# A change to a kernel

A Trainium2 kernel in raw Bass. Each change is traced through the code before it is run; then its result is given, and at the end why.

## The inputs

From the reference program:

~~~python
D_MODEL = 1024
BATCH = 1
SEQ = 128
DEPTH = 2
DEC_BATCH = 1
DEC_SEQ = 1024
PAST_LEN = 256
GRID_W = 64
D_HY = 512
HY_ORDER = 2
HY_EMB = 33
HY_FFN = 64
HY_FAST_DECAY = 0.3
HY_SLOW_DECAY = 1.5
HY_TARGET = 1e-2
AT_HEADS = 4
AT_DH = 64
AT_DV = 2 * AT_DH
D_AT = AT_HEADS * AT_DV
Q_BLOCK = 128
ROPE_BASE = 10000.0
D_PL = 512
POOL_WINDOWS = (2, 4, 8, 16)
POOL_GC = D_PL // 4
N_BRANCH = 3
NORM_EPS = 1e-6
IN_SPLITS = (3 * D_HY, D_HY, AT_HEADS * 2 * AT_DH, AT_HEADS * 2 * AT_DH, AT_HEADS * AT_DV, D_AT, D_PL, D_PL, N_BRANCH * D_MODEL)
D_IN = 3 * D_HY + D_HY + 2 * AT_HEADS * 2 * AT_DH + AT_HEADS * AT_DV + D_AT + 2 * D_PL + N_BRANCH * D_MODEL
kernel_name = "hybrid_hyena_diffattn_pool_dit_step"
F32 = jnp.float32
_drawn_inputs = setup_inputs
def setup_inputs(seed: int = 0) -> dict:
    key = jax.random.key(seed)
    ks = iter(jax.random.split(key, 40))
    def nrm(shape, s):
        return jax.random.normal(next(ks), shape, F32) * s
    D = D_MODEL
    return {
        'x_prompt': nrm((BATCH, SEQ, D), 1.0),
        'x_sample': nrm((DEC_BATCH, DEC_SEQ, D), 1.0),
        'cache_k': nrm((DEC_BATCH, DEPTH, PAST_LEN, AT_HEADS, 2, AT_DH), 1.0),
        'cache_v': nrm((DEC_BATCH, DEPTH, PAST_LEN, AT_HEADS, AT_DV), 1.0),
        'c': nrm((DEC_BATCH, D), 1.0),
        'c_ctx': nrm((D,), 1.0),
        'norm_g': 1.0 + nrm((DEPTH, D), 0.05),
        'w_ada': nrm((DEPTH, D, 3 * D), 0.5 * D ** -0.5),
        'b_ada': nrm((DEPTH, 3 * D), 0.02),
        'w_in': nrm((DEPTH, D, D_IN), D ** -0.5),
        'hy_conv_w': nrm((DEPTH, 3, 3 * D_HY), 0.5),
        'hy_conv_b': nrm((DEPTH, 3 * D_HY), 0.02),
        'hy_f_w1': nrm((DEPTH, HY_EMB, HY_FFN), HY_EMB ** -0.5),
        'hy_f_b1': nrm((DEPTH, HY_FFN), 0.1),
        'hy_f_w2': nrm((DEPTH, HY_FFN, HY_FFN), HY_FFN ** -0.5),
        'hy_f_b2': nrm((DEPTH, HY_FFN), 0.1),
        'hy_f_w3': nrm((DEPTH, HY_FFN, 2 * HY_ORDER * D_HY), HY_FFN ** -0.5),
        'hy_freq': 1.0 + nrm((DEPTH, 2, HY_FFN), 0.1),
        'hy_bias': nrm((DEPTH, HY_ORDER, D_HY), 0.5),
        'q_norm_g': 1.0 + nrm((DEPTH, AT_DH), 0.05),
        'k_norm_g': 1.0 + nrm((DEPTH, AT_DH), 0.05),
        'lam_q': nrm((DEPTH, 2, AT_DH), 0.1),
        'lam_k': nrm((DEPTH, 2, AT_DH), 0.1),
        'subln_g': 1.0 + nrm((DEPTH, AT_DV), 0.05),
        'pool_w': nrm((DEPTH, 4, POOL_GC, POOL_GC), POOL_GC ** -0.5),
        'pool_scale': 1.0 + nrm((DEPTH, D_PL), 0.1),
        'w_hy_o': nrm((DEPTH, D_HY, D), D_HY ** -0.5),
        'w_at_o': nrm((DEPTH, D_AT, D), D_AT ** -0.5),
        'w_pl_o': nrm((DEPTH, D_PL, D), D_PL ** -0.5),
        'w_out': nrm((DEPTH, D, D), D ** -0.5),
    }
def setup_inputs(seed=0):
    import zlib
    import numpy as np
    out = dict(_drawn_inputs(seed))
    spreads = {}
    factors = {'cache_k': 4.847,
     'cache_v': 4.224,
     'hy_conv_b': 31.905,
     'hy_f_w1': 9.304,
     'hy_f_b1': 24.27,
     'hy_f_w2': 9.015,
     'hy_f_b2': 23.571,
     'hy_f_w3': 10.3,
     'hy_freq': 23.27,
     'q_norm_g': 8.0,
     'lam_q': 8.0,
     'lam_k': 8.0,
     'subln_g': 8.0,
     'pool_scale': 3.858}
    for name, (base, spread) in spreads.items():
        noise = np.random.default_rng([zlib.crc32(name.encode()), seed]).standard_normal(out[name].shape)
        drawn = base * np.exp(spread * noise) if base else spread * noise
        out[name] = __import__('jax').numpy.asarray(drawn.astype(out[name].dtype))
    for name, factor in factors.items():
        out[name] = (out[name] * factor).astype(out[name].dtype)
    return out
~~~

## The kernel

This version passes the check below. Parts that the changes do not touch are left out, as marked.

~~~python
import math
from contextlib import ExitStack, contextmanager
import numpy as np
import concourse.bass as bass
from concourse import mybir
ALU = mybir.AluOpType
ACT = mybir.ActivationFunctionType
AX_X = mybir.AxisListType.X
F32 = mybir.dt.float32
F32R = mybir.dt.float32r
P = 128
D_MODEL = 1024
DEPTH = 2
TS = 1024
TP = 128
NT = TS + TP
PAST = 256
KD = D_MODEL // P
BR = 512
CT = BR // P
# ... lines 21 to 25 left out
FOLD = TS // 2
NK = FOLD // P
# ... lines 28 to 32 left out
QT = TS // P
# ... lines 34 to 46 left out
class Chain:
    def __init__(self, eng, sem):
        self.eng, self.sem, self.base, self.n = eng, sem, 0, 0
    def mark(self, ins):
        ins.then_inc(self.sem, 1)
        self.n += 1
    def settle(self):
        self.eng.wait_ge(self.sem, self.base + self.n)
# ... lines 55 to 64 left out
class Phase:
    def __init__(self, nc, ctx, name):
        self.nc, self.ctx, self.name, self.sems = nc, ctx, name, []
    def sb(self, name, shape, dt=F32):
        return self.ctx.enter_context(self.nc.sbuf_tensor(f"{self.name}_{name}", shape, dt))
    def sem(self, name):
# ... lines 71 to 76 left out
        ph = Phase(nc, ctx, name)
# ... lines 78 to 97 left out
def build(nc, A, O):
    with ExitStack() as top:
# ... lines 100 to 103 left out
        ps = top.enter_context(nc.psum_tensor("ps", [P, 8, 512], F32))
# ... lines 105 to 111 left out
        x_state = scratch("x_state", [DEPTH + 1, P, KD, NT])
# ... lines 113 to 116 left out
        H_dram = scratch("H_dram", [DEPTH, 2, 8, P, 3, BR])
        Hp_dram = scratch("Hp_dram", [DEPTH, 2, P, 3, BR])
        hinv = scratch("hinv", [DEPTH, 2, P, CT * 2])
        tables = scratch("tables", [32, 2, P, BR])
        split = scratch("split", [TILES_F, 2, P, NK, P])
        with phase(nc, "start") as ph:
            s_in = ph.sem("in")
# ... lines 124 to 129 left out
        modn = keep("modn", [P, 2 * KD, 2])
        cond_kept = scratch("cond_kept", [P, 2, D_MODEL])
        sums = keep("sums", [P, NT // P])
        filters(nc, A, ps, modn, cond_kept, ident, ones, sums, x_state, H_dram, Hp_dram, hinv, split)
        with nc.Fori(0, DEPTH) as l, nc.sbuf_tensor("low", [P, CT, NT], F32) as low, \
                nc.sbuf_tensor("aux", [P, 4 * WHY], F32) as aux:
            qraw, kraw = (aux[:, 2 * i * NT:2 * (i + 1) * NT].rearrange("p (c n) -> p c n", c=2) for i in range(2))
            fold = aux[:, 0:2 * CT * FOLD].rearrange("p (a c n) -> p a c n", a=2, c=CT)
            with ExitStack() as hctx:
                def sb(name, shape, dt=F32, ctx=hctx):
                    return ctx.enter_context(nc.sbuf_tensor(name, shape, dt))
# ... lines 141 to 165 left out
UNITS_F = 2 * DEPTH
TILES_F = 17
F_ORDER = tuple(range(8)) + (16,) + tuple(range(8, 16))
def reduce_and_sin(dve, chain, pre, ang, cyc, bias, freq):
    chain(dve.tensor_scalar(ang.rearrange("p (c n) -> p c n", c=3), pre, bias, freq, ALU.add, ALU.mult))
    chain(dve.tensor_scalar(cyc, ang, 1.0 / (2 * math.pi), ROUNDER, ALU.mult, ALU.add))
    chain(dve.tensor_scalar(cyc, cyc, ROUNDER, None, ALU.subtract))
    for part in (TWO_PI_A, TWO_PI_B, TWO_PI_C):
        chain(dve.scalar_tensor_tensor(out=ang, in0=cyc, scalar=-part, in1=ang, op0=ALU.mult, op1=ALU.add))
    return dve.tensor_scalar(ang, ang, PI_IN, -PI_IN, ALU.min, ALU.max)
def filters(nc, A, ps, modn, cond_kept, ident, ones, sums, x_state, H_dram, Hp_dram, hinv, split):
    NU, NS = UNITS_F, TILES_F
# ... lines 178 to 194 stand in the diff
        xh = ph.sb("xh", [P, 4, NK, BR], F32R)
        xl = ph.sb("xl", [P, 4, NK, BR], F32R)
        xp = ph.sb("xp", [P, 2, BR])
        w1, w2 = (xp[0:rows, i, 0:DEPTH * HY_FFN].rearrange("p (d n) -> p d n", d=DEPTH) for i, rows in enumerate((HY_EMB, P)))
        mid = ph.sb("mid", [1, BR])
        sgn = ph.sb("sgn", [1, P])
        draw = ph.sb("draw", [P, 2, NK, P])
        dh = ph.sb("dh", [P, 3, NK, P], F32R)
# ... lines 203 to 226 stand in the diff
            return n * NG + 3 * ct + f // 2
        def odd_group(n, ct, f):
            return n * NG + GA + 2 * ct + f // 2
        def group(n, ct, f):
            return odd_group(n, ct, f) if f in (1, 3) else even_group(n, ct, f)
        def folded(n, ct, f):
            return n * 4 * CT + (2 * CT if f in (1, 3) else 0) + 2 * ct + f // 2
# ... lines 234 to 236 left out
        def rows_of(t):
            if 8 <= t < 16:
                return tuple(range(NK))
            return (0, 1) if t in (0, 1, 2, 3, 16) else (2, 3)
# ... lines 241 to 244 left out
        with nc.Block() as block:
            @block.sync
            def _(sp):
# ... lines 248 to 257 left out
                def load_w3(n):
                    if n:
                        sp.wait_ge(S["w3l"], n)
                    for d in range(2):
                        sp.dma_start(w3[d * HY_FFN:(d + 1) * HY_FFN], A["w3"][n // 2, n % 2]).then_inc(S["w3"], 16)
                def load_decay(u):
                    if u >= 2:
                        sp.wait_ge(S["taps"], 2 * u - 2)
                    sp.dma_start(decay[:, u % 2], A["decay"][:, u % CT]).then_inc(s_dec[u % 2], 16)
                def load_parts(m):
                    t, b = F_ORDER[m % NS], m % 3
                    if m < 2 * NS:
                        sp.wait_ge(s_kept[(m - NS) % 3], 32 * ((m - NS) // 3) + 32)
                    if m - 3 < NS:
                        sp.wait_ge(s_kept[b], 32 * ((m - 3) // 3) + 32)
                    sp.wait_ge(S["H"], m - 2)
# ... lines 274 to 285 stand in the diff
                    t = F_ORDER[m % NS]
# ... lines 287 to 322 stand in the diff
                    for half in range(2):
                        sp.dma_start(hid[0][p][half * HY_FFN:(half + 1) * HY_FFN].bitcast(F32),
                                     hid[1][p][0:HY_FFN].bitcast(F32)).then_inc(S["dup"], 16)
                sp.wait_ge(S["dup"], 64)
# ... lines 327 to 378 stand in the diff
                def network(i):
                    if i == 0:
                        pe.wait_ge(S["net"], 112)
# ... lines 382 to 387 left out
                def squares_sum(k):
                    pe.wait_ge(S["xsq"], k + 1)
                    for i in range(NT // P):
# ... lines 391 to 404 stand in the diff
                        pe.wait_ge(S["w3l"], n + 1)
                        pe.wait_ge(S["ang"], 2)
                        if n:
                            pe.wait_ge(S["hpo"], n)
# ... lines 409 to 411 left out
                        for c in range(CT):
                            for i, x in enumerate(hid[n // 2]):
# ... lines 414 to 423 left out
                def turn(n, ct, f):
                    g = group(n, ct, f)
                    if f < 4:
                        pe.wait_ge(S["fold"], 2 * folded(n, ct, f) + 2)
# ... lines 428 to 434 left out
                    for q in range(4 if f < 4 else 3):
                        if f < 4:
                            src = fold[:, folded(n, ct, f) % 4, q * P:(q + 1) * P]
                        else:
                            src = (both[:, ct, 0, TS:NT], both[:, ct, 1, TS:NT], both[:, ct, 0, FOLD:FOLD + P])[q]
                        last = pe.transpose(bank[:, q * P:(q + 1) * P], src, ident[:])
                    last.then_inc(S["tr"], 1)
                def prompt_spectrum(n):
# ... lines 443 to 445 left out
                    for i, src in enumerate((0, 1, 0)):
                        last = pe.matmul(ps[:, 2 + i, :], dp[:, i, :], xp[:, src, :], start=True, stop=True)
                    last.then_inc(S["hpm"], 1)
                def spectrum(n, s):
# ... lines 450 to 456 stand in the diff
                        pe.wait_ge(S["dl"], m + 1)
                    else:
                        before = len(range(m % 3, NS, 3))
                        pe.wait_ge(s_spl[m % 3], 32 * (m // 3 + 1 - before))
                    if m >= 2:
                        pe.wait_ge(S["hout"], m - 1)
                    arr = ((0, 2), (1, 3))[8 <= t < 16][t % 2]
                    rows = rows_of(t)
                    mid_row = t in (0, 2, 16)
                    bank = ps[:, m % 2, :]
                    if mid_row:
                        pe.matmul(bank, sgn[:], mid[:], start=True, stop=False)
                    for k, row in enumerate(rows):
                        for i, (w, x) in enumerate(((dh, xh), (dh, xl), (dl, xh))):
# ... lines 471 to 475 left out
                for k in range(2):
                    squares_sum(k)
# ... lines 478 to 495 stand in the diff
                    for s in range(NS):
                        spectrum(n, s)
# ... lines 498 to 501 left out
                        if n + 1 < NU:
# ... lines 503 to 507 left out
            def _(dve):
# ... lines 509 to 524 left out
                def decayed(n, ct, d):
                    u = n * CT + ct
                    dve.wait_ge(S["h3"], 2 * u + d + 1)
                    if d == 0:
                        dve.wait_ge(s_dec[u % 2], 16 * (u // 2) + 16)
                        if n:
                            dve.wait_ge(S["fold"], 2 * folded(n - 1, ct, 3) + 2)
                            dve.wait_ge(S["tr"], group(n - 1, ct, 4) + 1)
                            dve.wait_ge(S["abs"], u - CT + 1)
                        elif ct == 0:
# ... lines 535 to 542 stand in the diff
                    if d == 1:
                        dve.wait_ge(S["taps"], 2 * u + 2)
                        dve.wait_ge(S["f0"], n + 1)
                        dve.tensor_copy(both[:, ct, :, 0:TS + 1:TS],
                                        first[:, 2 * ct:2 * ct + 2].unsqueeze(1).to_broadcast([P, 2, 2])
                                        ).then_inc(S["fix"], 1)
                def magnitude(n, ct):
                    u = n * CT + ct
# ... lines 551 to 557 stand in the diff
                        dve.scalar_tensor_tensor(out=a[:, cols], in0=a[:, cols], scalar=1.0, in1=b[:, cols], op0=ALU.mult,
                                                 op1=ALU.max, accum_out=l1[:, n % 2, ct, st:st + 1]).then_inc(S["l1"], 1)
                def folds(n, ct, f):
                    q = folded(n, ct, f)
# ... lines 562 to 564 left out
                    elif q == 0:
                        dve.wait_ge(S["xmm"], KD)
                    buf, src = fold[:, q % 4], both[:, ct, f // 2, :]
                    near, far = slice(1, FOLD), slice(TS - 1, FOLD, -1)
                    if f in (1, 3):
                        dve.tensor_copy(buf[:, 0:1], src[:, (0, FOLD)[f // 2]:(0, FOLD)[f // 2] + 1]).then_inc(S["fold"], 1)
                        dve.tensor_tensor(buf[:, 1:], src[:, near], src[:, far], ALU.add if f == 3 else ALU.subtract
                                          ).then_inc(S["fold"], 1)
                        return
                    e = once[f // 2]
                    if ct or n:
                        p, c = divmod(n * CT + ct - 1, CT)
                        dve.wait_ge(S["fold"], 2 * folded(p, c, f) + 2)
                        if f == 0:
                            dve.wait_ge(S["quarter"], n * CT + ct)
                    if f == 0:
                        chain(dve.tensor_copy(e[:, 0:FOLD + 1:FOLD], src[:, 0:FOLD + 1:FOLD]))
                        chain(dve.tensor_tensor(e[:, 1:FOLD], src[:, near], src[:, far], ALU.add))
                        dve.wait_ge(S["abs"], n * CT + ct + 1)
                        dve.tensor_copy(src[:, FOLD:FOLD + 1], e[:, FOLD // 2:FOLD // 2 + 1]).then_inc(S["quarter"], 1)
# ... lines 585 to 587 left out
                    for i, op in enumerate((ALU.add, ALU.subtract) if f == 0 else (ALU.subtract, ALU.add)):
                        dve.tensor_tensor(buf[:, i * FOLD // 2:(i + 1) * FOLD // 2], e[:, 0:FOLD // 2], e[:, FOLD:FOLD // 2:-1], op
                                          ).then_inc(S["fold"], 1)
                def low_part(n, ct, f):
# ... lines 592 to 596 left out
                                          xh[:, f, :, cols].bitcast(F32), ALU.subtract).then_inc(S["evl"], 1)
                    else:
# ... lines 599 to 604 stand in the diff
                        dve.wait_ge(S["invst"], 16 * (n - 1))
                    at = inv[:, n % 2]
                    chain(dve.tensor_scalar(at, l1[:, n % 2], EPS, None, ALU.add))
                    dve.reciprocal(at, at).then_inc(S["inv"], 1)
                def matrix_low(m):
                    dve.wait_ge(S["dh"], m + 1)
                    if m >= 3:
                        dve.wait_ge(s_kept[m % 3], 32 * (m // 3))
                        dve.wait_ge(S["H"], m - 2)
                    k = len(rows_of(F_ORDER[m % NS]))
                    dve.tensor_tensor(dl[:, m % 3, 0:k], draw[:, m % 2, 0:k], dh[:, m % 3, 0:k].bitcast(F32), ALU.subtract
                                      ).then_inc(S["dl"], 1)
                chain(dve.memset(once[1][:, 0:1], 0.0))
                dve.wait_ge(S["xmm"], KD)
                dve.tensor_copy(sums[:], ps[:, 5, 0:NT // P]).then_inc(S["ssm"], 1)
                for ct in range(CT):
# ... lines 621 to 625 left out
                    for f in (0, 2):
                        folds(0, ct, f)
# ... lines 628 to 635 stand in the diff
                folds(0, 0, 1)
                for n in range(NU):
                    for s in range(NS):
                        m = n * NS + s
                        for ct, f in odd_groups(s + 1):
                            folds(n, ct, f)
                        if n + 1 < NU:
# ... lines 643 to 649 left out
                        if n + 1 < NU:
# ... lines 651 to 657 left out
                                low_part(n + 1, ct, f)
                            if s == 15:
# ... lines 660 to 678 stand in the diff
                        nc.scalar.activation(xs[k], xs[k], ACT.Square).then_inc(S["xsq"], 1)
                squares((0, 1))
# ... lines 681 to 687 left out
                def w3_high(n):
                    act.wait_ge(S["w3c"], 2 * (n + 1))
                    if n:
                        act.wait_ge(S["h3"], 2 * CT * n)
                    nc.scalar.copy(w3s[:, 0], w3c[:])
# ... lines 693 to 708 stand in the diff
                    bank, cols = ps[:, 6 + g % 2, :], slice(ct * P, (ct + 1) * P)
                    if f < 4:
                        if n and ct == 0:
                            act.wait_ge(S["H"], (n - 1) * NS + (NS if f in (1, 3) else 9))
                        nc.scalar.copy(xh[:, f, :, cols], bank.rearrange("p (k c) -> p k c", c=P)).then_inc(S["evh"], 1)
                    else:
                        if n and ct == 0:
                            act.wait_ge(S["hpm"], n)
                        nc.scalar.copy(xp[:, :, cols], bank[:, 0:2 * P].rearrange("p (k c) -> p k c", c=P)
                                       ).then_inc(S["evh"], 1)
                def matrix_high(m):
                    act.wait_ge(s_din[m % 2], 16 * (m // 2) + 16)
                    if m >= 3:
                        act.wait_ge(s_kept[m % 3], 32 * (m // 3))
                        act.wait_ge(S["H"], m - 2)
                    k = len(rows_of(F_ORDER[m % NS]))
                    nc.scalar.copy(dh[:, m % 3, 0:k], draw[:, m % 2, 0:k]).then_inc(S["dh"], 1)
                def spectrum_out(m):
                    act.wait_ge(S["H"], m + 1)
                    if m >= 2:
                        act.wait_ge(s_st[m % 2], 32 * (m // 2))
                    nc.scalar.copy(hout[:, m % 2, :], ps[:, m % 2, :]).then_inc(S["hout"], 1)
# ... lines 731 to 737 left out
                for f in (0, 2, 4):
                    high_part(0, CT - 1, f)
# ... lines 740 to 751 stand in the diff
                        for ct, f in odd_groups(s):
                            high_part(n, ct, f)
                        if n + 1 < NU:
                            if s == 1:
                                w3_high(n + 1)
                            if s in (4, 6, 8, 10):
# ... lines 758 to 763 stand in the diff
    NQ = 2 * HEADS
    CACHE_T = PAST // P
    with phase(nc, "qkv") as ph:
        wv = ph.sb("wv", [P, KD, BR])
        wvh = ph.sb("wvh", [P, KD, BR], F32R)
        wvl = ph.sb("wvl", [P, KD, BR], F32R)
        u = ph.sb("u", [P, 2, NT])
        wide = ph.sb("wide", [P, NT])
        out = ph.sb("out", [P, 2, BR])
# ... lines 773 to 786 left out
        S = {n: ph.sem(n) for n in names}
        s_x = [ph.sem(f"x{k}") for k in range(KD)]
        s_w, s_st, s_vst = (S["w0"], S["w1"]), (S["st0"], S["st1"]), (S["vst0"], S["vst1"])
# ... lines 790 to 798 left out
        with nc.Block() as block:
            @block.sync
            def _(sp):
                def load_x(k):
                    if k >= 4:
                        sp.wait_ge(S["nlo"], k - 3)
                    sp.dma_start(xk(k), x_state[l, :, k]).then_inc(s_x[k], 16)
                def load_w(t):
                    if t >= 2:
                        sp.wait_ge(S["lo"], t - 1)
                    src = A["w_qk"][l, t] if t < NQ else A["w_mg"][l, t - NQ]
                    sp.dma_start(raws[t % 2][:] if t <= NQ else raws[0][:], src).then_inc(s_w[t % 2], 16)
# ... lines 811 to 816 left out
                def store(t):
                    sp.wait_ge(S["qr"], t + 1)
                    sp.dma_start(qk.rearrange("a h p n -> (a h) p n")[t], rot[:, t % 2]).then_inc(s_st[t % 2], 16)
# ... lines 820 to 850 left out
                for b in range(2):
                    sp.wait_ge(s_st[b], 16 * (NQ // 2))
# ... lines 853 to 856 left out
                for t in range(CACHE_T):
                    src = A["cache_k"][l, t * P:(t + 1) * P, 0:P].rearrange("p (c n) -> p c n", c=2)
                    for d in range(2):
                        sp.dma_start(craw[:, t, :, d], src).then_inc(S["q"], 16)
# ... lines 861 to 1106 left out
WPL = TS + TP + 3 * PAD
WHY = NT + 4
T_PL, T_Z, T_END = 12, 16, 28
def mixers_in(nc, A, l, ps, pr, mod, modn, cond_kept, hh, hl, v, aux, fold, fraw, fwh, fwl, mix):
    with phase(nc, "mixin") as ph:
# ... lines 1112 to 1125 left out
        S = {n: ph.sem(n) for n in names}
        s_w, s_st, s_sh, s_pst = (S["w0"], S["w1"]), (S["st0"], S["st1"]), (S["sh0"], S["sh1"]), (S["pst0"], S["pst1"])
        s_y, s_zst = (S["y0"], S["y1"]), (S["zst0"], S["zst1"])
        raws = (raw0, fraw)
        condb, araw, waste = pout[:, :, 0:D_MODEL], grow[:, :, 0:D_MODEL], diff[:, 0, 0:D_MODEL]
        NA = 3 * KD
        s_ain = (S["ain0"], S["ain1"])
# ... lines 1133 to 1139 left out
        with nc.Block() as block:
            @block.sync
            def _(sp):
# ... lines 1143 to 1167 left out
                def load_ada(i):
                    if i >= 2:
                        sp.wait_ge(S["ada"], 2 * (i - 1))
                    sp.dma_start(araw[:, i % 2], A["w_ada"][l, i]).then_inc(s_ain[i % 2], 16)
# ... lines 1172 to 1308 left out
            def _(dve):
# ... lines 1310 to 1314 left out
                def modulation(i):
                    if i == 0:
                        dve.wait_ge(S["cond"], 16)
                    dve.wait_ge(s_ain[i % 2], 16 * (i // 2) + 16)
                    for st in range(2):
                        if 2 * i + st:
                            dve.wait_ge(S["ada"], 2 * i + st)
                        dst = mod[:, 2 * KD + i, st:st + 1] if i < KD else modn[:, i - KD, st:st + 1]
                        dve.tensor_tensor_reduce(waste, araw[:, i % 2], condb[:, st], 1.0, 0.0, ALU.mult, ALU.add, dst
                                                 ).then_inc(S["ada"], 1)
# ... lines 1325 to 1346 left out
                for st in range(2):
                    at = mod[:, 2 * KD:3 * KD, st]
                    dve.tensor_tensor(at, at, pr("b_ada")[:, 2 * KD:3 * KD], ALU.add).then_inc(S["bada"], 1)
                def pooled(g):
# ... lines 1351 to 1353 left out
                    src, n, step = pu[:, b, :], WPL, 1
                    for level in range(g + 1):
# ... lines 1356 to 1358 left out
                        src, step = dst, 2 * step
# ... lines 1360 to 1383 left out
def long_conv(nc, A, l, ps, ident, v, fold, mix, H_dram, Hp_dram, hinv, tables):
    NS, NB, Q = 32, 28, FOLD // 2
    with phase(nc, "conv") as ph:
# ... lines 1387 to 1390 left out
        dh = ph.sb("dh", [P, 4, BR], F32R)
        dl = ph.sb("dl", [P, 4, BR], F32R)
# ... lines 1393 to 1398 left out
        dp = ph.sb("dp", [P, 4, P])
        inv = ph.sb("inv", [P, 2, CT * 2])
# ... lines 1401 to 1404 left out
        S = {n: ph.sem(n) for n in names}
# ... lines 1406 to 1729 left out
def halves(dve, dst, src, sem):
    Q = FOLD // 2
# ... lines 1732 to 1734 left out
def attention(nc, A, O, l, ps, pr, ident, ones, qk, vrows, mix, hh, hl, low, qraw, kraw, craw, fraw, fwh, fwl,
# ... lines 1736 to 1739 left out
    G = 2
    UNITS = [(u, u * P, 0, KEYS) for u in range(QT)] + [(QT, TS, KEYS, TP)]
# ... lines 1742 to 1745 left out
    with phase(nc, "attn") as ph:
# ... lines 1747 to 1770 left out
        S = {n: ph.sem(n) for n in names}
# ... lines 1772 to 1777 left out
        NU, NPV, NX = len(UNITS), QT // G + 1, 2 * len(UNITS)
# ... lines 1779 to 1800 left out
        with nc.Block() as block:
            @block.sync
            def _(sp):
                def load(h):
# ... lines 1805 to 1810 left out
                    for t in range(CACHE_T):
                        src = A["cache_k"][l, t * P:(t + 1) * P, hc].rearrange("p (c n) -> p c n", c=2)
# ... lines 1813 to 1871 left out
            def _(pe):
# ... lines 1873 to 1912 left out
                def turn(h, u, f):
# ... lines 1914 to 1921 left out
                    at, cnt = fills[u][f]
# ... lines 1923 to 2010 left out
            def _(act):
# ... lines 2012 to 2045 left out
                def high(h, u, f):
                    act.wait_ge(S["tr"], f_all * h + F_OF[u] + f + 1)
                    at, cnt = fills[u][f]
# ... lines 2049 to 2129 left out
            def _(dve):
# ... lines 2131 to 2137 left out
                dve.sem_inc(S["st"], 32)
# ... lines 2139 to 2141 left out
                def split(h):
# ... lines 2143 to 2161 left out
                def combine(h, u):
                    dve.wait_ge(S["exp"], NX * h + 2 * u + 4)
                    z0, z1, to = total[:, u % 2, 0:1], total[:, u % 2, 1:2], ratio[:, u % 2:u % 2 + 1]
                    at = 2 * (u // G) + members(u // G).index(u)
# ... lines 2166 to 2173 left out
                def low(h, u, f):
                    dve.wait_ge(S["wh"], f_all * h + F_OF[u] + f + 1)
                    at, cnt = fills[u][f]
# ... lines 2177 to 2226 left out
        S = {n: ph.sem(n) for n in names}
# ... lines 2228 to 2365 left out
def output(nc, A, O, l, ps, mod, merged, mh, ml, raw, wh, wl, ones, sums, x_state):
    TT = NT // P
    with phase(nc, "out") as ph:
# ... lines 2369 to 2373 left out
        S = {n: ph.sem(n) for n in names}
        s_w, s_x, s_st = (S["w0"], S["w1"]), (S["x0"], S["x1"]), (S["st0"], S["st1"])
# ... lines 2376 to 2379 left out
        with nc.Block() as block:
            @block.sync
            def _(sp):
                def load(m):
# ... lines 2384 to 2390 left out
                    sp.dma_start(x[:, b], x_state[l, :, m, :]).then_inc(s_x[b], 16)
                def store(m):
                    sp.wait_ge(S["xo"], m + 1)
                    for dst in (x_state[l + 1], O["y"]):
                        sp.dma_start(dst[:, m, :], x[:, m % 2]).then_inc(s_st[m % 2], 16)
# ... lines 2396 to 2401 left out
                for b in range(2):
                    sp.wait_ge(s_st[b], 32 * (KD // 2))
# ... lines 2404 to 2422 left out
            def _(pool):
# ... lines 2424 to 2427 left out
                for m in range(KD):
                    if m + 2 < KD:
                        low(m + 2)
                    if 1 <= m < KD - 1:
# ... lines 2432 to 2434 left out
                        pool.tensor_tensor(acc[:], acc[:], squared(m), ALU.add).then_inc(S["acc"], 1)
# ... lines 2436 to 2456 left out
            def _(dve):
# ... lines 2458 to 2463 left out
                for m in range(KD):
# ... lines 2465 to 2473 left out
                    dve.scalar_tensor_tensor(out=three[:, 0:2], in0=bank[:, 0:2, 0:CH], scalar=g[:, 1:2],
                                             in1=three[:, 0:2], op0=ALU.mult, op1=ALU.add).then_inc(S["xo"], 1)
# ... lines 2476 to 2479 left out
def _transform(length, kind, k, at):
    k, at = np.asarray(k, np.float64), np.asarray(at, np.float64)
# ... lines 2482 to 2503 left out
def constants():
# ... lines 2505 to 2551 left out
    inv = 1.0 / (10000.0 ** (np.arange(0, half_dim, 2) / half_dim))
# ... lines 2553 to 2565 left out
def _tiles(w):
    d, k, m = w.shape
    return w.reshape(d, k // P, P, m // P, P).transpose(0, 3, 2, 1, 4)
def _columns(v):
    return v.reshape(v.shape[0], -1, P).transpose(0, 2, 1)
def lay_out(I):
    w_in = I["w_in"]
    cols = lambda a, b: _tiles(w_in[:, :, a:b])
    A = {}
    x = np.concatenate([I["x_sample"][0], I["x_prompt"][0]]).T
    A["x"] = x.reshape(KD, P, NT).transpose(1, 0, 2)
# ... lines 2577 to 2579 left out
    A["w_v"] = w_in[:, :, 3072:3584].reshape(DEPTH, KD, P, BR).transpose(0, 2, 1, 3)
    A["w_mg"] = np.concatenate([cols(5120, 8192), A["w_mix"][:, 0:2]], axis=1)
# ... lines 2582 to 2591 stand in the diff
    A["w3"] = I["hy_f_w3"].reshape(DEPTH, HY_FFN, 2, 2, CT, P).transpose(0, 3, 1, 2, 4, 5)
    A["hy_bias"] = I["hy_bias"].reshape(DEPTH, 2, CT, P).transpose(0, 1, 3, 2)
    A["pool_w"] = I["pool_w"].transpose(0, 2, 1, 3)
    A["cache_k"] = I["cache_k"][0].reshape(DEPTH, PAST, BR)
    A["cache_v"] = I["cache_v"][0].reshape(DEPTH, PAST, BR)
# ... lines 2597 to 2622 left out
    A = {n: nc.dram_tensor(f"in_{n}", a.shape, F32, kind="ExternalInput").ap() for n, a in arrays.items()}
# ... lines 2624 to 2630 left out
~~~

## The check

Each version is built for the chip and then run in the instruction-level simulator with its race detector on. The run must end, and the outputs must be finite and agree with the reference within bounds. A version can fail by a data race, a semaphore race, a deadlock, NaN or inf, wrong values, a read of memory that it has not written, or a refusal by the build. The simulator fills memory that was never written with NaN and refuses most reads of bytes that still belong to an earlier tile.

## Change 1, to the kernel above

~~~diff
--- before.py
+++ after.py
@@ -178,17 +178,18 @@
     NA = 2 * KD
     GA, GB = 3 * CT, 2 * CT
     NG = GA + GB
+    MODS = {at: i for i, at in enumerate([(1, 14), (1, 16), (2, 0), (2, 14), (2, 16)]
+                                         + [(3, s) for s in (0, 2, 3, 5, 6, 8, 9, 11, 13, 14, 16)])}
     with phase(nc, "fspec") as ph:
         fpar = ph.sb("fpar", [P, 4])
         hid = [(ph.sb(f"h2h{l}", [P, NT], F32R), ph.sb(f"h2l{l}", [P, NT], F32R)) for l in range(DEPTH)]
         w3 = ph.sb("w3", [P, 2, CT, P])
-        w3c = ph.sb("w3c", [P, CT, P])
         w3s = ph.sb("w3s", [P, 3, CT, P], F32R)
         decay = ph.sb("decay", [P, 2, NT])
         xb = ph.sb("xb", [P, 4, NT])
         both = ph.sb("both", [P, CT, 2, NT])
-        condc = ph.sb("condc", [P, KD, 2])
         once = [ph.sb(f"once{i}", [P, FOLD + 1]) for i in range(2)]
+        w3c = once[0][:, 0:BR].rearrange("p (c m) -> p c m", c=CT)
         l1 = ph.sb("l1", [P, 2, CT, 2])
         inv = ph.sb("inv", [P, 2, CT, 2])
         fold = ph.sb("fold", [P, 4, FOLD])
@@ -203,24 +204,24 @@
         dl = ph.sb("dl", [P, 3, NK, P], F32R)
         dp = ph.sb("dp", [P, 3, P])
         hout = ph.sb("hout", [P, 2, BR])
-        araw = ph.sb("araw", [P, 2, D_MODEL])
-        hpout = araw[:].rearrange("p a n -> p (a n)")[:, 0:3 * BR].rearrange("p (a n) -> p a n", a=3)
+        araw = ph.sb("araw", [P, D_MODEL])
+        hpo = ph.sb("hpo", [P, 3, BR])
+        hpout = hpo[:]
         names = ("net", "dup", "pre", "ang", "sin", "hi", "lo", "dve", "in", "w3", "w3c", "w3h", "w3l", "dec0", "dec1", "h3",
                  "f0", "taps", "fix", "abs", "fold", "tr", "evh", "evl", "l1", "inv", "invst", "dh", "dl", "H", "hout", "st0",
-                 "st1", "din0", "din1", "ain0", "ain1", "ada", "modn", "scond", "ccol", "scol", "cst", "hpm", "hpo",
+                 "st1", "din0", "din1", "ain", "ada", "scond", "cst", "hpm", "hpo",
                  "hpst", "w2z", "x", "cond", "xsq", "xmm", "ssm", "quarter", "kept0", "kept1", "kept2", "spl0", "spl1",
                  "spl2")
         S = {n: ph.sem(n) for n in names}
         s_dec, s_st, s_din = (S["dec0"], S["dec1"]), (S["st0"], S["st1"]), (S["din0"], S["din1"])
-        s_ain = (S["ain0"], S["ain1"])
         s_kept, s_spl = (S["kept0"], S["kept1"], S["kept2"]), (S["spl0"], S["spl1"], S["spl2"])
         s_xin = [ph.sem(f"xin{k}") for k in range(KD)]
         pre = ps[:, 2:5, 0:CH]
         spare = fold[:].rearrange("p a n -> p (a n)")[:, 0:NT]
         bufs = (both[:, 2, 1], xb[:, 0], xb[:, 1], xb[:, 2], xb[:, 3], spare)
         xs = bufs + bufs[1:3]
-        condb = both[:, 3, :, 0:D_MODEL]
-        adaw = araw[:].rearrange("p b (k m) -> p b k m", m=P)
+        condb = xb[:, 2:4].rearrange("p a n -> p (a n)")[:, 0:2 * D_MODEL].rearrange("p (a n) -> p a n", a=2)
+        waste = draw[:].rearrange("p a k n -> p (a k n)")
         first = ps[:, 5, 16:16 + 2 * CT]
         z, ang, cyc, h1, h2 = (both[0:HY_EMB, 0, 0], both[:, 0, 1], both[:, 1, 0], both[:, 1, 1], both[:, 2, 0])
         def even_group(n, ct, f):
@@ -274,12 +275,6 @@
                     n = len(rows_of(t))
                     for i, dst in enumerate((dh, dl)):
                         sp.dma_start(dst[:, b, 0:n].bitcast(F32), split[t, i][:, 0:n]).then_inc(s_spl[b], 16)
-                def keep_parts(m):
-                    t, b = F_ORDER[m], m % 3
-                    n = len(rows_of(t))
-                    sp.wait_ge(S["dl"], m + 1)
-                    for i, src in enumerate((dh, dl)):
-                        sp.dma_start(split[t, i][:, 0:n], src[:, b, 0:n].bitcast(F32)).then_inc(s_kept[b], 16)
                 def load_matrix(m):
                     if m >= 2:
                         sp.wait_ge(S["dl"], m - 1)
@@ -287,36 +282,26 @@
                     n = len(rows_of(t))
                     sp.dma_start(draw[:, m % 2, 0:n], A["dft_taps"][t][:, 0:n]).then_inc(s_din[m % 2], 16)
                 def load_ada(i):
-                    if i >= 2:
-                        sp.wait_ge(S["ada"], i - 1)
-                    sp.dma_start(adaw[:, i % 2], A["w_ada_first"][i]).then_inc(s_ain[i % 2], 16)
+                    if i:
+                        sp.wait_ge(S["ada"], 2 * i)
+                    sp.dma_start(araw[:], A["w_ada_first"][i]).then_inc(S["ain"], 16)
                 def load_x(k):
                     if k >= 6:
                         sp.wait_ge(S["xmm"], k - 4)
                     sp.dma_start(xs[k], A["x"][:, k]).then_inc(s_xin[k], 16)
-                def store_spectrum(m):
-                    l, o, t = m // NS // 2, m // NS % 2, F_ORDER[m % NS]
-                    src, sem = hout[:, m % 2, :], s_st[m % 2]
-                    sp.wait_ge(S["hout"], m + 1)
-                    if t == 16:
-                        sp.dma_start(H_dram[l, o, 0, :, 2, :], src).then_inc(sem, 32)
-                    elif t % 2 == 0:
-                        sp.dma_start(H_dram[l, o, t // 2, :, 0, :], src).then_inc(sem, 32)
-                    else:
-                        sp.dma_start(H_dram[l, o, t // 2, :, 1, :], src).then_inc(sem, 32)
-                sp.dma_start(condc[:], A["cond_cols"]).then_inc(S["ccol"], 16)
-                load_ada(0)
                 for k in range(3):
                     load_x(k)
                 load_w3(0)
-                load_ada(1)
                 for k in range(3, 6):
                     load_x(k)
-                sp.dma_start(condb, A["cond"].to_broadcast([P, 2, D_MODEL])).then_inc(S["cond"], 16)
                 for u in range(2):
                     load_decay(u)
                 for k in range(6, KD):
                     load_x(k)
+                sp.dma_start(sgn[:], A["sgn"]).then_inc(S["in"], 16)
+                sp.dma_start(dp[:], A["dft_prompt_taps"]).then_inc(S["in"], 16)
+                for m in range(2):
+                    load_matrix(m)
                 sp.wait_ge(S["hi"], 1)
                 sp.wait_ge(S["lo"], 1)
                 for p in range(2):
@@ -327,52 +312,31 @@
                 for p in range(2):
                     sp.dma_start(hid[1][p][0:HY_FFN].bitcast(F32), hid[1][p][HY_FFN:P].bitcast(F32)
                                  ).then_inc(S["dup"], 16)
-                sp.dma_start(sgn[:], A["sgn"]).then_inc(S["in"], 16)
-                sp.dma_start(dp[:], A["dft_prompt_taps"]).then_inc(S["in"], 16)
-                for m in range(2):
-                    load_matrix(m)
-                sp.wait_ge(S["scond"], 1)
-                sp.dma_start(cond_kept, condb).then_inc(S["cst"], 16)
-                for i in range(2, 9):
-                    load_ada(i)
-                for u in range(2, CT):
+                sp.wait_ge(S["xmm"], KD)
+                sp.dma_start(condb, A["cond"].to_broadcast([P, 2, D_MODEL])).then_inc(S["cond"], 16)
+                load_ada(0)
+                for u in range(2, CT + 2):
                     load_decay(u)
-                    for i in range(9 + 2 * (u - 2), 11 + 2 * (u - 2)):
-                        load_ada(i)
-                for i in range(13, NA):
-                    load_ada(i)
-                for u in range(CT, CT + 2):
-                    load_decay(u)
-                sp.dma_start(x_state[0], A["x"]).then_inc(S["x"], 16)
                 for n in range(NU):
                     if n + 1 < NU:
                         load_w3(n + 1)
                     for s in range(NS):
                         m = n * NS + s
-                        if m:
-                            store_spectrum(m - 1)
                         if m + 2 < NS:
                             load_matrix(m + 2)
                         elif m + 2 < NU * NS:
                             load_parts(m + 2)
-                        if n == 0:
-                            keep_parts(m)
                         if n + 1 < NU and s in (3, 5, 7, 9):
                             u = (n + 1) * CT + (s - 3) // 2 + 2
                             if u < NU * CT:
                                 load_decay(u)
-                        if s == 3:
-                            sp.wait_ge(S["inv"], n + 1)
-                            sp.dma_start(hinv[n // 2, n % 2], inv[:, n % 2].rearrange("p a b -> p (a b)")
-                                         ).then_inc(S["invst"], 16)
-                            sp.wait_ge(S["hpo"], n + 1)
-                            sp.dma_start(Hp_dram[n // 2, n % 2], hpout).then_inc(S["hpst"], 16)
-                store_spectrum(NU * NS - 1)
-                sp.wait_ge(s_st[0], 32 * (NU * NS // 2))
-                sp.wait_ge(s_st[1], 32 * (NU * NS // 2))
+                        if m == 2:
+                            sp.wait_ge(S["scond"], 1)
+                            sp.dma_start(cond_kept, condb).then_inc(S["cst"], 16)
+                            sp.dma_start(x_state[0], A["x"]).then_inc(S["x"], 16)
+                        if (n, s) in MODS and 1 <= MODS[n, s] + 1 < NA:
+                            load_ada(MODS[n, s] + 1)
                 sp.wait_ge(S["x"], 16)
-                sp.wait_ge(S["invst"], 16 * NU)
-                sp.wait_ge(S["hpst"], 16 * NU)
                 sp.wait_ge(S["cst"], 16)
             @block.tensor
             def _(pe):
@@ -391,14 +355,6 @@
                         last = pe.matmul(ps[:, 5, i:i + 1], xs[k][:, i * P:(i + 1) * P], ones[:, 0:1],
                                          start=(k == 0 and i == 0), stop=(k == KD - 1), skip_group_check=True)
                     last.then_inc(S["xmm"], 1)
-                def modulation(i):
-                    if i == 0:
-                        pe.wait_ge(S["scol"], 1)
-                    pe.wait_ge(s_ain[i % 2], 16 * (i // 2) + 16)
-                    for k in range(KD):
-                        last = pe.matmul(ps[:, 0, 2 * i:2 * i + 2], adaw[:, i % 2, k, :], condc[:, k, :], start=(k == 0),
-                                         stop=(k == KD - 1))
-                    last.then_inc(S["ada"], 1)
                 def hidden_to_taps(n, ct, d):
                     k = (n * CT + ct) * 2 + d
                     if d == 0 and ct == 0:
@@ -450,7 +406,6 @@
                     m, t = n * NS + s, F_ORDER[s]
                     if s == 0:
                         pe.wait_ge(S["evl"], group(n, CT - 1, 4) + 1)
-                        pe.wait_ge(S["modn"], 1)
                     if s == 9:
                         pe.wait_ge(S["evl"], group(n, CT - 1, 3) + 1)
                     if n == 0:
@@ -478,18 +433,13 @@
                 network(1)
                 for k in range(2, KD):
                     squares_sum(k)
-                    if k < 5:
-                        modulation(k - 2)
                 pe.wait_ge(S["dup"], 96)
                 for ct in range(CT):
                     for d in range(2):
                         hidden_to_taps(0, ct, d)
-                        modulation(3 + 2 * ct + d)
                     if ct:
                         for f in (0, 2, 4):
                             turn(0, ct - 1, f)
-                for i in range(11, NA):
-                    modulation(i)
                 for f in (0, 2, 4):
                     turn(0, CT - 1, f)
                 for n in range(NU):
@@ -535,8 +485,6 @@
                             dve.wait_ge(S["lo"], 1)
                         elif ct == 2:
                             dve.wait_ge(S["xmm"], KD)
-                        elif ct == 3:
-                            dve.wait_ge(S["cst"], 16)
                     dve.tensor_tensor(both[:, ct, d, :].rearrange("p (c n) -> p c n", c=3), pre,
                                       decay[:, u % 2, :].rearrange("p (c n) -> p c n", c=3), ALU.mult
                                       ).then_inc(S["taps"], 1)
@@ -551,7 +499,7 @@
                     dve.wait_ge(S["abs"], u + 1)
                     if ct == 0 and n >= 2:
                         dve.wait_ge(S["inv"], n - 1)
-                    a, b = (xb[:, 2 * (u % 2) + i] for i in range(2))
+                    a, b = xb[:, 0], xb[:, 1]
                     for st, cols in enumerate((slice(0, TS), slice(TS, NT))):
                         if 2 * u + st:
                             dve.wait_ge(S["l1"], 2 * u + st)
@@ -599,6 +547,16 @@
                         if n:
                             dve.wait_ge(S["H"], (n - 1) * NS + 9)
                         dve.tensor_copy(mid[:, cols], bank[0:1, 2 * P:3 * P]).then_inc(S["evl"], 1)
+                def modulation(i):
+                    if i == 0:
+                        dve.wait_ge(S["scond"], 1)
+                        dve.wait_ge(S["dl"], NS)
+                    dve.wait_ge(S["ain"], 16 * i + 16)
+                    for st in range(2):
+                        if 2 * i + st:
+                            dve.wait_ge(S["ada"], 2 * i + st)
+                        dve.tensor_tensor_reduce(waste, araw[:], condb[:, st], 1.0, 0.0, ALU.mult, ALU.add,
+                                                 modn[:, i, st:st + 1]).then_inc(S["ada"], 1)
                 def norms(n):
                     dve.wait_ge(S["l1"], 2 * CT * (n + 1))
                     if n >= 2:
@@ -628,8 +586,6 @@
                     magnitude(0, ct)
                 for m in range(2):
                     matrix_low(m)
-                dve.wait_ge(S["ada"], NA)
-                dve.tensor_copy(modn[:].rearrange("p i s -> p (i s)"), ps[:, 0, 0:2 * NA]).then_inc(S["modn"], 1)
                 for f in (0, 2, 4):
                     low_part(0, CT - 1, f)
                 norms(0)
@@ -660,19 +616,39 @@
                                 norms(n + 1)
                             if s == 16:
                                 folds(n + 1, 0, 1)
+                        if (n, s) in MODS:
+                            modulation(MODS[n, s])
             @block.gpsimd
             def _(pool):
-                for n in range(NU):
+                def third_weights(n):
                     pool.wait_ge(S["w3"], 32 * (n + 1))
                     if n:
                         pool.wait_ge(S["w3l"], n)
-                    pool.tensor_tensor(w3c[:], w3[:, 0], w3[:, 1], ALU.add).then_inc(S["w3c"], 1)
+                        pool.wait_ge(S["fold"], 2 * folded(n - 1, CT - 1, 2) + 2)
+                    pool.tensor_tensor(w3c, w3[:, 0], w3[:, 1], ALU.add).then_inc(S["w3c"], 1)
                     pool.wait_ge(S["w3c"], 2 * n + 1)
                     pool.tensor_tensor(w3[:, 1], w3[:, 0], w3[:, 1], ALU.subtract).then_inc(S["w3c"], 1)
+                third_weights(0)
+                for n in range(1, NU):
+                    third_weights(n)
             @block.scalar
             def _(act):
-                act.wait_ge(S["ccol"], 16)
-                nc.scalar.activation(condc[:], condc[:], ACT.Silu).then_inc(S["scol"], 1)
+                def keep_parts(m):
+                    t, b = F_ORDER[m], m % 3
+                    n = len(rows_of(t))
+                    act.wait_ge(S["dl"], m + 1)
+                    for i, src in enumerate((dh, dl)):
+                        act.dma_start(split[t, i][:, 0:n], src[:, b, 0:n].bitcast(F32)).then_inc(s_kept[b], 16)
+                def store_spectrum(m):
+                    l, o, t = m // NS // 2, m // NS % 2, F_ORDER[m % NS]
+                    src, sem = hout[:, m % 2, :], s_st[m % 2]
+                    act.wait_ge(S["hout"], m + 1)
+                    if t == 16:
+                        act.dma_start(H_dram[l, o, 0, :, 2, :], src).then_inc(sem, 32)
+                    elif t % 2 == 0:
+                        act.dma_start(H_dram[l, o, t // 2, :, 0, :], src).then_inc(sem, 32)
+                    else:
+                        act.dma_start(H_dram[l, o, t // 2, :, 1, :], src).then_inc(sem, 32)
                 def squares(ks):
                     for k in ks:
                         act.wait_ge(s_xin[k], 16)
@@ -693,16 +669,14 @@
                     nc.scalar.copy(w3s[:, 1:3], w3[:]).then_inc(S["w3h"], 1)
                 w3_high(0)
                 squares((4, 5, 6, 7))
-                act.wait_ge(S["cond"], 16)
-                nc.scalar.activation(condb, condb, ACT.Silu).then_inc(S["scond"], 1)
                 def absolute(n, ct):
                     u = n * CT + ct
                     act.wait_ge(S["fix"], u + 1)
-                    if u >= 2:
-                        act.wait_ge(S["l1"], 2 * u - 2)
+                    if u:
+                        act.wait_ge(S["l1"], 2 * u)
                     else:
                         act.wait_ge(S["xmm"], KD)
-                    nc.scalar.activation(xb[:, 2 * (u % 2):2 * (u % 2) + 2], both[:, ct], ACT.Abs).then_inc(S["abs"], 1)
+                    nc.scalar.activation(xb[:, 0:2], both[:, ct], ACT.Abs).then_inc(S["abs"], 1)
                 def high_part(n, ct, f):
                     g = group(n, ct, f)
                     act.wait_ge(S["tr"], g + 1)
@@ -740,12 +714,24 @@
                 for n in range(NU):
                     for s in range(NS):
                         m = n * NS + s
+                        if m:
+                            store_spectrum(m - 1)
+                        if n == 0:
+                            keep_parts(m)
                         if m + 2 < NS:
                             matrix_high(m + 2)
                         spectrum_out(m)
+                        if s == 3:
+                            act.wait_ge(S["inv"], n + 1)
+                            act.dma_start(hinv[n // 2, n % 2], inv[:, n % 2].rearrange("p a b -> p (a b)")
+                                          ).then_inc(S["invst"], 16)
+                            act.wait_ge(S["hpo"], n + 1)
+                            act.dma_start(Hp_dram[n // 2, n % 2], hpout).then_inc(S["hpst"], 16)
+                        if m == 1:
+                            act.wait_ge(S["cond"], 16)
+                            nc.scalar.activation(condb, condb, ACT.Silu).then_inc(S["scond"], 1)
                         if s == 0:
                             act.wait_ge(S["hpm"], n + 1)
-                            act.wait_ge(S["ada"], NA)
                             if n:
                                 act.wait_ge(S["hpst"], 16 * n)
                             nc.scalar.copy(hpout, ps[:, 2:5, :]).then_inc(S["hpo"], 1)
@@ -758,6 +744,11 @@
                                 absolute(n + 1, (s - 4) // 2)
                             for ct, f in even_groups(s):
                                 high_part(n + 1, ct, f)
+                store_spectrum(NU * NS - 1)
+                act.wait_ge(s_st[0], 32 * (NU * NS // 2))
+                act.wait_ge(s_st[1], 32 * (NU * NS // 2))
+                act.wait_ge(S["invst"], 16 * NU)
+                act.wait_ge(S["hpst"], 16 * NU)
 def keys_values(nc, A, O, l, ps, par, pr, modn, mod, ident, ones, sums, x_state, hh, hl, low, qraw, kraw, craw, raws,
                 fwh, fwl, lam, gain, qk, vrows):
     TT = NT // P
@@ -2582,10 +2573,9 @@
     A["w_o"] = np.stack([_tiles(I[n]) for n in ("w_hy_o", "w_at_o", "w_pl_o")], axis=1)
     A["w_out"] = _tiles(I["w_out"])
     ada = I["w_ada"].transpose(0, 2, 1).reshape(DEPTH, 3 * KD, P, D_MODEL)
-    A["w_ada_first"] = _tiles(I["w_ada"][0:1, :, 0:2 * D_MODEL])[0]
+    A["w_ada_first"] = ada[0, 0:2 * KD]
     A["w_ada"] = np.stack([np.concatenate([ada[l, 2 * KD:], ada[min(l + 1, DEPTH - 1), 0:2 * KD]]) for l in range(DEPTH)])
     A["cond"] = np.stack([I["c_ctx"], I["c"][0]])[None]
-    A["cond_cols"] = A["cond"][0].reshape(2, KD, P).transpose(2, 1, 0)
     conv = np.concatenate([I["hy_conv_w"], I["hy_conv_b"][:, None]], axis=1)
     A["conv"] = np.roll(conv.reshape(DEPTH, 4, 12, P).transpose(0, 2, 3, 1), CT, axis=1)
     A["w1"], A["w2"] = I["hy_f_w1"], I["hy_f_w2"]
~~~

### Trace

1. Hunks in order.
 - `MODS` maps (n, s) to 16 modulation indices. `w3c` becomes `once[0][:, 0:BR]`. `condc` goes.
 - `araw` shrinks to one slot. `hpo` is a new buffer. `condb` moves to `xb[:, 2:4]`, and `waste` views `draw`. Semaphores `ain0`, `ain1`, `modn`, `ccol` and `scol` go; `ain` appears.
 - SP: `keep_parts`, `store_spectrum` and the `hinv` and `Hp_dram` stores leave. Matrix loads come earlier. `cond` loads after `xmm`. `load_ada` follows `MODS`.
 - PE: `modulation` in PSUM bank 0 goes, with the `modn` wait.
 - DVE: the `cst` wait goes, `magnitude` uses `xb[:, 0]` and `xb[:, 1]`, and `modulation` is a reduce.
 - Pool: `third_weights` with a `fold` wait.
 - ACT: takes the stores and the late Silu. `absolute` uses one pair of `xb` and waits for `l1` at 2u.
 - Host: `w_ada_first` is relaid; `cond_cols` goes.

2. Space. Per partition: `w3c` −2048 bytes, `condc` −64, `araw` −4096, `hpo` +6144. The net is −64 bytes, so no new pressure.

3. `w3c` inside `once[0]`, n = 0. Can `folds(0, 0, 0)` overwrite it while it is read? `decayed` waits for `h3`, and PE waits `pe.wait_ge(S["w3l"], n + 1)` before the taps. The producer of `w3l` is left out, but it is the low part, made from `w3c` after the high copy. The fold comes after both reads.

4. The same alias, n = 1. Pool waits for `fold` at 2*folded(0, 3, 2)+2 = 2*7+2 = 16. The last user of `once[0]` in unit 0 is `folds(0, 3, 0)`, folded index 6, whose counts are 13 and 14. Count 16 lies beyond it. At n = 3 the wait is 2*(32+7)+2 = 80, of the same form. The odd folds between (indices 8 to 15) use only `buf` and `src`. Unit 1's even folds need `h3` made from the new weights, so they cannot begin before the Pool write is consumed. No cycle arises: `w3_high(1)` runs at s = 1 of iteration 0, and count 16 is reached before the DVE loop.

5. One reader has its own semaphore: `dve.tensor_copy(src[:, FOLD:FOLD + 1], e[:, FOLD // 2:FOLD // 2 + 1])` increments `quarter` and reads column 256, inside the 512 columns of `w3c`. Does Pool's `fold` wait cover it? The two `buf` operations that follow on VectorE carry the `fold` increments. The Trainium skill (PSUM page) says the VectorE queue is strict FIFO and that engine-attached updates fire on completion. The skill warns that this does not make same-engine read-after-write safe, but the question here is a read preceding a later instruction's completion. ACT already relies on the same shape: `nc.scalar.copy(w3s[:, 0], w3c[:])` has no increment and is covered by the following `w3h`. The access is ordered, though it is the thinnest link.

6. `condb` in `xb[:, 2:4]`: 2*NT = 2304 columns hold 2048. Those bytes were `xs[3]` and `xs[4]`. SP waits `sp.wait_ge(S["xmm"], KD)`, after PE has read all eight, and PE waited for `xsq` from ACT. `absolute` and `magnitude` now touch only slots 0 and 1. ACT waits for `cond` at 16 before Silu. SP and DVE wait for `scond`. No printed line writes slots 2 or 3 again. The removed `cst` wait guarded `both[:, 3]`, which no longer holds cond.

7. Single `xb` pair. `absolute(u)` waits for `l1` at 2u, both parts of `magnitude(u-1)`. At u = 0 it waits for `xmm`, covering `xs[6]` and `xs[7]`. Does this deadlock? Before the loop DVE runs `folds(0, ct, f)` and then `magnitude(0, ct)`; `folds(0, 1, 0)` waits for `abs` at 2, which needs `l1` at 2 from `magnitude(0, 0)`, already issued. u = 2 and 3 behave alike. Inside the unit loop ACT issues `absolute` at s = 4, 6, 8, 10. The DVE placement of `magnitude(n+1, ct)` is left out. A magnitude placed after the next ct's f = 0 fold would block, but no printed line shows such a placement.

8. ACT queue. At iteration m `keep_parts(m)` waits for `dl` at m+1. `spectrum_out(m)` already waits for `H` at m+1, and that spectrum needs `dl` at m+1; `matrix_high(m + 2)` now stands behind that wait too, but `dl` at m+1 comes from `matrix_low(m)`, whose `dh` copy ACT issued earlier in `matrix_high(m)`, so this adds no cycle. `matrix_high(m + 2)` waits for the kept semaphore of m−1, issued one iteration earlier. For m = 3: `matrix_high(5)` needs `s_kept[2]` at 32, from `keep_parts(2)`. `store_spectrum(m-1)` precedes `spectrum_out(m)`, and that waits for the store of m−2, from iteration m−1. At s = 3 `inv` at n+1 comes from `norms(0)` before the loop, and for later n from the previous unit. `hpo` at n+1 was incremented by ACT at s = 0. The last stores are waited for: 34 per parity times 32, `invst` at 64, `hpst` at 64. DMAs from ACT are legal HWDGE.

9. SP reads of `split`: `load_parts(17)` at m = 15 waits for `s_kept[0]` at 32 for tile 0, and `s_kept[2]` at 32*4+32 = 160, the fifth keep on slot 2 (m = 2, 5, 8, 11, 14). ACT issues it at iteration 14. `load_parts(19)` at m = 17 needs `keep_parts(16)`, from ACT iteration 16. Both are reachable.

10. `modulation`. `waste` is 2*4*128 = 1024 wide, equal to `araw` and `condb[:, st]`. Is `draw` still in use? `dve.wait_ge(S["dl"], NS)` follows all 17 low parts, each waiting for `dh`, and no matrix is loaded later. i = 0 at (1, 14) needs `ain` at 16, issued before the loop. SP at (1, 14) then waits for `ada` at 2 and loads i = 1. i = 1 at (1, 16) needs `ain` at 32. The last, i = 15 at (3, 16), needs 256, loaded at (3, 14). `MODS` has 5 + 11 = 16 entries, equal to NA, and 15+1 is rejected by `< NA`.

11. Can SP's stop at a `MODS` point starve DVE? At (2, 0) SP has already issued `load_w3(3)` and the parts of m+2. DVE reaches the end of (2, 0) with parts up to m+1. The last decay of a unit is loaded at s ≤ 9, before s = 14. At m = 2 SP waits for `scond`, which ACT gives at m = 1 with matrices 0 to 3 loaded. No cycle.

12. Values. Row block `ada[0, i]` puts output 128i+p on partition p with D on the free axis, so the reduce yields the same entry as the old matmul. `st` 0 is `c_ctx` in both layouts. `mixers_in` uses the same reduce form.

13. Remaining waits. `hpout` no longer shares `araw`, so dropping the `ada` wait is sound; `hpst` at 16n guards its reuse. Bank 0 has no modulation result, so PE's `modn` wait has no subject. `in` still totals the same loads. The `modn` writes at (3, 16) end inside the block.

14. No fault is established. The riskiest access is Pool's write of `w3c` over `once[0]`, closed by `pool.wait_ge(S["fold"], 2 * folded(n - 1, CT - 1, 2) + 2)`. The residual risks are the `quarter` read of step 5, which could show as a race, and the unprinted `magnitude` placement of step 7, which could show as a deadlock. The forecast is a pass.

Verdict before the run: it passes the check (chance of passing: 77 in 100).

### Result

The version passed the check.

## Why change 1 passed

A near version deadlocked:

~~~text
DeadlockException: Deadlock detected!
simulate(): machine quiescent with 7 timeline(s) still parked — deadlock:
  Core 0: DVE waits for ACT, ACT waits for PL, PL waits for DVE.
  The program has branches, so an instruction said to be still to come may never run.
  Core 0: DVE is stuck at I-2305 (EventSemaphore, just before kernel.py:573): fspec_dh (Sem128) is 3 and must be >= 4. ACT I-3480 (TensorCopy, kernel.py:717) would add 1, but comes 1 instruction after I-3479, where ACT is stuck; 13 more instructions would add to it.
[cut]
~~~

From that version to this one (the hunks that bear on the fault; one other is left out):

~~~diff
--- before.py
+++ after.py
@@ -621,51 +621,33 @@
             @block.gpsimd
             def _(pool):
-                def keep_parts(m):
-                    t, b = F_ORDER[m], m % 3
-                    n = len(rows_of(t))
-                    pool.wait_ge(S["dl"], m + 1)
-                    for i, src in enumerate((dh, dl)):
-                        pool.dma_start(split[t, i][:, 0:n], src[:, b, 0:n].bitcast(F32)).then_inc(s_kept[b], 16)
-                def store_spectrum(m):
-                    l, o, t = m // NS // 2, m // NS % 2, F_ORDER[m % NS]
-                    src, sem = hout[:, m % 2, :], s_st[m % 2]
-                    pool.wait_ge(S["hout"], m + 1)
-                    if t == 16:
-                        pool.dma_start(H_dram[l, o, 0, :, 2, :], src).then_inc(sem, 32)
-                    elif t % 2 == 0:
-                        pool.dma_start(H_dram[l, o, t // 2, :, 0, :], src).then_inc(sem, 32)
-                    else:
-                        pool.dma_start(H_dram[l, o, t // 2, :, 1, :], src).then_inc(sem, 32)
                 def third_weights(n):
                     pool.wait_ge(S["w3"], 32 * (n + 1))
                     if n:
                         pool.wait_ge(S["w3l"], n)
-                        pool.wait_ge(S["fold"], 2 * folded(n, CT - 1, 2) + 2)
+                        pool.wait_ge(S["fold"], 2 * folded(n - 1, CT - 1, 2) + 2)
                     pool.tensor_tensor(w3c, w3[:, 0], w3[:, 1], ALU.add).then_inc(S["w3c"], 1)
                     pool.wait_ge(S["w3c"], 2 * n + 1)
                     pool.tensor_tensor(w3[:, 1], w3[:, 0], w3[:, 1], ALU.subtract).then_inc(S["w3c"], 1)
                 third_weights(0)
-                for n in range(NU):
-                    if n + 1 < NU:
-                        third_weights(n + 1)
-                    for s in range(NS):
-                        m = n * NS + s
-                        if m:
-                            store_spectrum(m - 1)
-                        if n == 0:
-                            keep_parts(m)
-                        if s == 3:
-                            pool.wait_ge(S["inv"], n + 1)
-                            pool.dma_start(hinv[n // 2, n % 2], inv[:, n % 2].rearrange("p a b -> p (a b)")
-                                           ).then_inc(S["invst"], 16)
-                            pool.wait_ge(S["hpo"], n + 1)
-                            pool.dma_start(Hp_dram[n // 2, n % 2], hpout).then_inc(S["hpst"], 16)
-                store_spectrum(NU * NS - 1)
-                pool.wait_ge(s_st[0], 32 * (NU * NS // 2))
-                pool.wait_ge(s_st[1], 32 * (NU * NS // 2))
-                pool.wait_ge(S["invst"], 16 * NU)
-                pool.wait_ge(S["hpst"], 16 * NU)
+                for n in range(1, NU):
+                    third_weights(n)
             @block.scalar
             def _(act):
+                def keep_parts(m):
+                    t, b = F_ORDER[m], m % 3
+                    n = len(rows_of(t))
+                    act.wait_ge(S["dl"], m + 1)
+                    for i, src in enumerate((dh, dl)):
+                        act.dma_start(split[t, i][:, 0:n], src[:, b, 0:n].bitcast(F32)).then_inc(s_kept[b], 16)
+                def store_spectrum(m):
+                    l, o, t = m // NS // 2, m // NS % 2, F_ORDER[m % NS]
+                    src, sem = hout[:, m % 2, :], s_st[m % 2]
+                    act.wait_ge(S["hout"], m + 1)
+                    if t == 16:
+                        act.dma_start(H_dram[l, o, 0, :, 2, :], src).then_inc(sem, 32)
+                    elif t % 2 == 0:
+                        act.dma_start(H_dram[l, o, t // 2, :, 0, :], src).then_inc(sem, 32)
+                    else:
+                        act.dma_start(H_dram[l, o, t // 2, :, 1, :], src).then_inc(sem, 32)
                 def squares(ks):
                     for k in ks:
@@ -733,7 +715,17 @@
                     for s in range(NS):
                         m = n * NS + s
+                        if m:
+                            store_spectrum(m - 1)
+                        if n == 0:
+                            keep_parts(m)
                         if m + 2 < NS:
                             matrix_high(m + 2)
                         spectrum_out(m)
+                        if s == 3:
+                            act.wait_ge(S["inv"], n + 1)
+                            act.dma_start(hinv[n // 2, n % 2], inv[:, n % 2].rearrange("p a b -> p (a b)")
+                                          ).then_inc(S["invst"], 16)
+                            act.wait_ge(S["hpo"], n + 1)
+                            act.dma_start(Hp_dram[n // 2, n % 2], hpout).then_inc(S["hpst"], 16)
                         if m == 1:
                             act.wait_ge(S["cond"], 16)
~~~

The riskiest point is Pool's write of `w3c`, which now lies in `once[0]`, the buffer of the f = 0 folds. It must come after the old unit's last use and before the new unit's taps. `pool.wait_ge(S["fold"], 2 * folded(n - 1, CT - 1, 2) + 2)` does this: at n = 1 it asks for 2*7+2 = 16, which VectorE reaches with the even folds of unit 0, before its unit loop.

The near version used `folded(n, CT - 1, 2)`, so it asked for 2*23+2 = 48, a count from unit 1's own last even fold. Those folds need `h3` from the weights that Pool had yet to write. Pool also carried `keep_parts` after `third_weights(n + 1)`. Stuck there, it likely never issued `keep_parts(0)`; ACT then stops in `matrix_high(3)`, likely on `s_kept[0]` at 32. I-3480 is the `dh` copy that does not come, and DVE waits with `fspec_dh` at 3 for 4. That matches the printed ring DVE, ACT, PL.

Moving the stores to ACT takes them out from behind Pool's wait, but would not cure the wrong index alone (not run): the taps would still wait for Pool. The rule comes from the code: a wait before producing an input must not count that input's consumers.

On a chip. No chip run of this version is shown, and a pass in the simulator leaves that open.

The trace in hindsight. The forecast was right. Step 4 decided it: count 16 lies beyond `folds(0, 3, 0)` at 13 and 14, is reached before the DVE loop, and unit 1's folds need the new weights. Steps 8 and 9 close the stores moved to ACT. The result settles, for the simulator only, the `quarter` read of step 5 and the `magnitude` placement of step 7. Step 3 (producer of `w3l`) and step 7 (placement of `magnitude`) rested on left-out lines.

To carry over. When a buffer is aliased onto another loop's scratch, compute the reuse wait with numbers for the first trip, and check both that it lies beyond the old trip's last reader and that it is reachable without the data about to be written.
